# A change to a kernel

A Trainium2 kernel in Tile. Each change is traced through the code before it is run; then its result is given, and at the end why.

## The inputs

From the reference program:

~~~python
D_MODEL = 1024
BATCH = 1
SEQ = 1024
DEPTH = 1
D_MIX = D_MODEL
ATT_HEADS = 8
ATT_KV_HEADS = 2
ATT_HEAD_DIM = D_MIX // 16
ATT_WIDTH = ATT_HEADS * ATT_HEAD_DIM
ATT_KV_WIDTH = ATT_KV_HEADS * ATT_HEAD_DIM
WINDOW = 128
MLSTM_HEADS = 4
MLSTM_WIDTH = D_MIX - ATT_WIDTH
MLSTM_HEAD_DIM = MLSTM_WIDTH // MLSTM_HEADS
MLSTM_CHUNK = 64
QK_CONV_WIDTH = 4
IN_COLS = ATT_WIDTH + 2 * ATT_KV_WIDTH + 4 * MLSTM_WIDTH + 2 * MLSTM_HEADS
X_HEADS = 4
X_HEAD_DIM = D_MODEL // X_HEADS
MEM_LEN = 256
D_FF = 2816
FFN_CONV_WIDTH = 3
RMS_EPS = 1e-6
NEG_BIG = -1e30
kernel_name = 'hybrid_swa_mlstm_convffn_block'
_drawn_inputs = setup_inputs
def setup_inputs(seed: int = 0) -> dict:
    key = jax.random.key(seed)
    ks = jax.random.split(key, 22)
    f32 = jnp.float32
    def nrm(k, shape, scale):
        return jax.random.normal(k, shape, f32) * scale
    def gain(k, shape):
        return 1.0 + 0.02 * jax.random.normal(k, shape, f32)
    L = DEPTH
    f_bias = jnp.linspace(3.0, 6.0, MLSTM_HEADS, dtype=f32)
    return {
        'x': nrm(ks[0], (BATCH, SEQ, D_MODEL), 1.0),
        'mem': nrm(ks[1], (BATCH, MEM_LEN, D_MODEL), 1.0),
        'norm_mix_g': gain(ks[2], (L, D_MODEL)),
        'w_in': nrm(ks[3], (L, D_MODEL, IN_COLS), D_MODEL ** -0.5),
        'b_gate_if': jnp.concatenate(
            [nrm(ks[4], (L, MLSTM_HEADS), 0.1),
             f_bias[None] + nrm(ks[5], (L, MLSTM_HEADS), 0.1)], axis=-1),
        'conv_qk_w': nrm(ks[6], (L, QK_CONV_WIDTH, 2 * MLSTM_WIDTH), QK_CONV_WIDTH ** -0.5),
        'conv_qk_b': nrm(ks[7], (L, 2 * MLSTM_WIDTH), 0.02),
        'attn_sinks': nrm(ks[8], (L, ATT_HEADS), 0.5),
        'w_out': nrm(ks[9], (L, D_MIX, D_MODEL), D_MIX ** -0.5),
        'norm_xattn_g': gain(ks[10], (L, D_MODEL)),
        'norm_mem_g': gain(ks[11], (L, D_MODEL)),
        'wq_x': nrm(ks[12], (L, D_MODEL, X_HEADS * X_HEAD_DIM), D_MODEL ** -0.5),
        'wkv_x': nrm(ks[13], (L, D_MODEL, 2 * X_HEADS * X_HEAD_DIM), D_MODEL ** -0.5),
        'wo_x': nrm(ks[14], (L, X_HEADS * X_HEAD_DIM, D_MODEL), D_MODEL ** -0.5),
        'norm_ffn_g': gain(ks[15], (L, D_MODEL)),
        'w_up': nrm(ks[16], (L, D_MODEL, 2 * D_FF), D_MODEL ** -0.5),
        'conv_ffn_w': nrm(ks[17], (L, FFN_CONV_WIDTH, D_FF), FFN_CONV_WIDTH ** -0.5),
        'conv_ffn_b': nrm(ks[18], (L, D_FF), 0.02),
        'w_down': nrm(ks[19], (L, D_FF, D_MODEL), D_FF ** -0.5),
        'norm_final_g': gain(ks[20], (D_MODEL,)),
    }
def setup_inputs(seed=0):
    import zlib
    import numpy as np
    out = dict(_drawn_inputs(seed))
    spreads = {}
    factors = {'norm_mix_g': 7.131,
     'conv_qk_b': 42.356,
     'attn_sinks': 39.88,
     'norm_xattn_g': 8.0,
     'norm_mem_g': 8.0,
     'norm_ffn_g': 10.735,
     'conv_ffn_b': 30.078,
     'norm_final_g': 25.684}
    for name, (base, spread) in spreads.items():
        noise = np.random.default_rng([zlib.crc32(name.encode()), seed]).standard_normal(out[name].shape)
        drawn = base * np.exp(spread * noise) if base else spread * noise
        out[name] = jnp.asarray(drawn.astype(out[name].dtype))
    for name, factor in factors.items():
        out[name] = (out[name] * factor).astype(out[name].dtype)
    return out
~~~

## The kernel

This version passes the check below. Parts that the changes do not touch are left out, as marked.

~~~python
from contextlib import ExitStack
import concourse.bass as bass
import concourse.tile as tile
from concourse import mybir
from concourse.masks import make_identity
from concourse._compat import with_exitstack
F32 = mybir.dt.float32
F32R = mybir.dt.float32r
AF = mybir.ActivationFunctionType
ALU = mybir.AluOpType
AX = mybir.AxisListType
PSUM = bass.MemoryType.PSUM
DRAM = bass.MemoryType.DRAM
P = 128
S = 1024
D = 1024
KT = D // P
NB = S // P
HALF = 512
NM = 256
FF = 2816
NFF = FF // P
EPS = 1e-6
AH = 8
HD = 64
MH = 4
MD = 128
XH = 4
SLOT = 1024
WSLOT = 1024
NK = NFF // 2
PIECE = {"A11": 0, "S3": 1, "A12": 2, "A22": 3, "S1": 4, "S2": 5, "S4": 6}
class Pinned:
    on = False
    def __init__(self, tc, eng):
        self.tc, self.eng, self.last = tc, eng, None
    def __getattr__(self, name):
        f = getattr(self.eng, name)
        def call(*a, **k):
            ins = f(*a, **k)
            if Pinned.on:
                self.tc.keep_in_program_order(ins)
                self.last = ins.ins
            return ins
        return call
# ... lines 46 to 51 left out
):
    nc = tc.nc
    V, A, G, T = [Pinned(tc, e) for e in (nc.vector, nc.scalar, nc.gpsimd, nc.tensor)]
    const = ctx.enter_context(tc.tile_pool(name="const", bufs=1))
    wpool = ctx.enter_context(tc.tile_pool(name="wpool", bufs=3))
    big = ctx.enter_context(tc.tile_pool(name="big", bufs=33, reuse_waits="tile"))
    scr = ctx.enter_context(tc.tile_pool(name="scr", bufs=1, space=DRAM))
    mm = ctx.enter_context(tc.tile_pool(name="mm", bufs=3, space=PSUM))
    sm = ctx.enter_context(tc.tile_pool(name="sm", bufs=5, space=PSUM))
    def slot(name, dt=F32, pool=None):
        return (pool or big).tile([P, SLOT], dt, tag="t", name=name)
    def full(name, dt=F32, pool=None):
        return slot(name, dt, pool)[:, :S]
    def ps_mm(name):
        return mm.tile([P, HALF], F32, tag="mm", name=name)
    def ps_sm(name):
        return sm.tile([P, HALF], F32, tag="sm", name=name)
    ident = const.tile([P, P], F32, name="ident")
    make_identity(nc, ident)
    ones = const.tile([P, P], F32, name="ones")
    V.memset(ones, 1.0)
    mhalf = const.tile([P, NB], F32, name="mhalf")
    V.memset(mhalf, -0.5)
    warm = const.tile([P, 1], F32, name="warm")
    A.activation(warm, ones[:, 0:1], AF.Square)
    vec = const.tile([P, 160], F32, name="vec")
    A.dma_start(vec, vectors)
    def col(i):
        return vec[:, i:i + 1]
    G_MIX, G_X, G_MEM, G_FFN, C_QK, B_QK, C_FF, B_FF = 0, 8, 16, 24, 32, 64, 72, 138
    bgate = const.tile([P, 8], F32, name="bgate")
    sink = const.tile([P, 8], F32, name="sink")
    nsink = const.tile([P, 8], F32, name="nsink")
    def small_vectors():
        nc.sync.dma_start(bgate, b_gate_if.partition_broadcast(P).rearrange("q o n -> q (o n)"))
        nc.sync.dma_start(sink, attn_sinks.partition_broadcast(P).rearrange("q o n -> q (o n)"))
    wi = [0]
    def load_w(views, width):
        wi[0] += 1
        raw = wpool.tile([P, WSLOT], F32, tag="raw", name=f"raw{wi[0]}")
        hi = wpool.tile([P, WSLOT], F32R, tag="ws", name=f"whi{wi[0]}", bufs=6)
        lo = wpool.tile([P, WSLOT], F32R, tag="ws", name=f"wlo{wi[0]}", bufs=6)
        for fn, src in views:
# ... lines 95 to 102 left out
    def w_cols(w, c0, n, k0=0, kn=KT):
        src = w[k0 * P:(k0 + kn) * P, c0:c0 + n].rearrange("(k p) c -> p k c", p=P)
        hi, lo = load_w([(lambda t: t.rearrange("p (k c) -> p k c", k=kn), src)], kn * n)
        return [t[:, :kn * n].rearrange("p (k c) -> p k c", k=kn) for t in (hi, lo)]
    def three(ps, whi, wlo, ahi, alo, first, last, wstat=True):
        if wstat:
            T.matmul(ps, lhsT=whi, rhs=ahi, start=first, stop=False)
            T.matmul(ps, lhsT=whi, rhs=alo, start=False, stop=False)
            return T.matmul(ps, lhsT=wlo, rhs=ahi, start=False, stop=last)
        else:
            T.matmul(ps, lhsT=ahi, rhs=whi, start=first, stop=False)
            T.matmul(ps, lhsT=ahi, rhs=wlo, start=False, stop=False)
            return T.matmul(ps, lhsT=alo, rhs=whi, start=False, stop=last)
# ... lines 116 to 130 left out
    def split_psum(ps, hi, lo, scale=None):
        if scale is None:
            A.copy(hi, ps)
            V.tensor_tensor(lo, ps, hi.bitcast(F32), op=ALU.subtract)
        else:
            A.activation(hi, ps, AF.Copy, scale=scale)
            V.scalar_tensor_tensor(lo, ps, scale, hi.bitcast(F32), op0=ALU.mult, op1=ALU.subtract)
    def split_full(src, name):
        hi, lo = full(name + "h", F32R), full(name + "l", F32R)
        A.copy(hi, src)
        V.tensor_tensor(lo, src, hi.bitcast(F32), op=ALU.subtract)
        return hi, lo
    def rstd_of(dst, src):
        G.tensor_scalar(dst, src, 1.0 / D, EPS, op0=ALU.mult, op1=ALU.add)
        n = dst.shape[1]
        G.tensor_tensor(dst, dst, mhalf[:, 0:1].broadcast_to([P, n]) if n > NB else mhalf[:, :n], op=ALU.pow)
    xT_d = xT.rearrange("(k p) t -> k p t", p=P)
    x1_d = scr.tile([KT, P, S], F32, name="x1_d")
    x2_d = scr.tile([S, D], F32, name="x2_d")
    pc_d = scr.tile([NFF // 2, 7, P, HALF], F32, name="pc_d")
    gate_d = scr.tile([8, S], F32, name="gate_d")
    r1 = const.tile([P, NB], F32, name="r1")
    hT = [(full(f"hh{k}", F32R), full(f"hl{k}", F32R)) for k in range(KT)]
    ssq = const.tile([P, NB], F32, name="ssq")
    xin = [[full(f"xin{hf}_{s}").rearrange("p (q t) -> p q t", q=2) for s in range(4)] for hf in range(2)]
    vraw = [full(f"vraw{s}")[:, :784].rearrange("p (k c) -> p k c", k=2) for s in range(4)]
    def load_x(hf, s):
        nc.sync.dma_start(xin[hf][s], xT_d[2 * s:2 * s + 2, :, hf * HALF:(hf + 1) * HALF].rearrange("k p t -> p k t"))
    Pinned.on = True
# ... lines 160 to 170 left out
    for _ in range(8):
# ... lines 172 to 174 left out
    def gained(hf, k):
        sl = slice(hf * HALF, (hf + 1) * HALF)
        split_psum(xin[hf][k // 2][:, k % 2, :], hT[k][0][:, sl], hT[k][1][:, sl], col(G_MIX + k))
    def squares(hf, s):
        src = xin[hf][s].rearrange("p q t -> p (q t)")
        if s == 0:
            A.activation(sqs[hf], src, AF.Square)
        else:
            t = wpool.tile([P, WSLOT], F32, tag="raw", name=f"sq1_{hf}_{s}")
            A.activation(t, src, AF.Square)
            V.tensor_tensor(sqs[hf], sqs[hf], t, op=ALU.add)
    def root_mean(hf):
        hs = slice(hf * 4, hf * 4 + 4)
        pr = ps_sm(f"pr1_{hf}")
        for i in range(4):
            for q in range(2):
                T.matmul(pr[:, i:i + 1], lhsT=sqs[hf][:, q * HALF + i * P:q * HALF + (i + 1) * P], rhs=ones[:, 0:1],
                         start=q == 0, stop=q == 1)
        V.tensor_copy(ssq[:, hs], pr[:, 0:4])
        rstd_of(r1[:, hs], ssq[:, hs])
    def root_rows(hf):
        dg = full(f"dg1_{hf}")[:, 0:HALF]
        pr = ps_sm(f"prbc{hf}")
        for i in range(4):
            sl = slice(i * P, (i + 1) * P)
            V.tensor_scalar(dg[:, sl], ident, r1[:, hf * 4 + i:hf * 4 + i + 1], None, op0=ALU.mult)
            T.matmul(pr[:, sl], lhsT=ones, rhs=dg[:, sl], start=True, stop=True)
        V.tensor_copy(rbc[:, hf * HALF:(hf + 1) * HALF], pr)
    vparts = []
    def first_weights(s):
        hi, lo = [full(f"v{q}{s}", F32R)[:, :784].rearrange("p (k c) -> p k c", k=2) for q in ("hi", "lo")]
        A.copy(hi, vraw[s])
        V.tensor_tensor(lo, vraw[s], hi.bitcast(F32), op=ALU.subtract)
        vparts.append((hi, lo))
    vs = full("vs").rearrange("p (i c) -> p i c", c=P)
    gat = const.tile([P, NB, 36], F32, name="gat")
# ... lines 211 to 213 left out
    va_last = const.tile([P, MH, 129], F32, name="va_last")
    G.memset(va_last[:, :, 128:129], 1.0)
    def value_tile(h):
        t = slot(f"va{h}")[:, :(NB - 1) * 129].rearrange("p (c d) -> p c d", c=NB - 1)
        G.memset(t[:, :, 128:129], 1.0)
        va[h] = [t[:, c, :] for c in range(NB - 1)] + [va_last[:, h, :]]
# ... lines 220 to 222 left out
    def first_values(hf, s):
        for k in (2 * s, 2 * s + 1):
            if k == KT - 1:
                root_mean(hf)
            whi, wlo = vparts[s]
            for i in range(4):
                if k == 0:
                    pvg[hf][i] = (ps_mm if hf == 0 and i < 3 else ps_sm)(f"pvg{hf}_{i}")
                sl = slice((hf * 4 + i) * P, (hf * 4 + i + 1) * P)
                three(pvg[hf][i][:, 0:392], whi[:, k % 2, :], wlo[:, k % 2, :], hT[k][0][:, sl], hT[k][1][:, sl],
                      k == 0, k == KT - 1, wstat=False)
    def keep_values(hf):
        for j, ps in enumerate(pvg[hf]):
            i = hf * 4 + j
            for h in (0, 1):
                A.activation(va[h][i][:, 0:128], ps[:, h * P:(h + 1) * P], AF.Copy, scale=r1[:, i:i + 1])
            V.tensor_scalar(vs[:, i, :], ps[:, 256:384], r1[:, i:i + 1], None, op0=ALU.mult)
            for q in range(2):
                V.scalar_tensor_tensor(gat[:, i, 32 * q:32 * q + 4], ps[:, 384 + 4 * q:388 + 4 * q], r1[:, i:i + 1],
                                       bgate[:, 4 * q:4 * q + 4], op0=ALU.mult, op1=ALU.add)
# ... lines 243 to 259 left out
    Pinned.on = False
# ... lines 261 to 264 left out
    with ExitStack() as actx:
        ap = actx.enter_context(tc.tile_pool(name="ap", bufs=1, reuse_waits="tile"))
        fg = gat[:, :, 32:36]
        e = const.tile([P, NB, 4], F32, name="e")
        V.scalar_tensor_tensor(e, fg, -1.0, fg, op0=ALU.mult, op1=ALU.max)
        A.activation(e, e, AF.Exp, scale=-1.0)
        z = const.tile([P, NB, 4], F32, name="z")
        V.tensor_scalar(z, e, 2.0, None, op0=ALU.add)
        V.reciprocal(z, z)
        V.tensor_tensor(z, z, e, op=ALU.mult)
        z2 = const.tile([P, NB, 4], F32, name="z2")
        V.tensor_tensor(z2, z, z, op=ALU.mult)
        pl = const.tile([P, NB, 4], F32, name="pl")
# ... lines 278 to 280 left out
        V.scalar_tensor_tensor(pl, pl, 1.0, z, op0=ALU.add, op1=ALU.mult)
        V.tensor_scalar(fg, fg, 0.0, None, op0=ALU.min)
        V.scalar_tensor_tensor(fg, pl, -2.0, fg, op0=ALU.mult, op1=ALU.add)
        tok = const.tile([P, NB, 36], F32, name="tok")
        def gate_rows():
# ... lines 286 to 305 left out
            mprev = const.tile([4, NB], F32, name="mprev")
# ... lines 307 to 315 left out
        def gate_columns(both):
            pg = ps_sm("pgt")
            for i in range(NB):
                T.transpose(pg[:, i * 36:(i + 1) * 36], both[:, i * P:(i + 1) * P], ident[0:36, 0:36])
            V.tensor_copy(tok.rearrange("p c h -> p (c h)"), pg[:, 0:NB * 36])
        bias8 = ap.tile([P, AH, 2 * P], F32, name="bias8")
# ... lines 322 to 331 left out
        for h in range(MH):
# ... lines 333 to 379 left out
            W = abc.rearrange("p (c t) -> p c t", t=P)
# ... lines 381 to 388 left out
            C = None
            for hf in range(2):
# ... lines 391 to 395 left out
                sc = ap.tile([P, HALF], F32, tag="w2", name=f"sc{h}_{hf}", bufs=8)
# ... lines 397 to 402 left out
                kt = ap.tile([P, HALF], F32, tag="w2", name=f"kt{h}_{hf}", bufs=8)
# ... lines 404 to 408 left out
                for ci in range(4):
# ... lines 410 to 416 left out
                    if c < NB - 1:
                        pu = pn[:, 256:385]
                        T.matmul(pu, lhsT=kt[:, cs], rhs=va[h][c], start=True, stop=True)
                        Cn = ap.tile([P, 129], F32, tag="C", name=f"C{h}_{c}", bufs=3)
# ... lines 421 to 425 left out
                        C = Cn
                    dn = ap.tile([P, 1], F32, tag="dn", name=f"dn{h}_{c}", bufs=4)
# ... lines 428 to 431 left out
                    ho = ap.tile([P, P], F32, tag="ho", name=f"ho{h}_{c}", bufs=3)
# ... lines 433 to 447 left out
        held, pos = None, [None]
        for j in range(4):
# ... lines 450 to 473 left out
            def scores(n0, j=j, qT=qT, skj=skj, nskj=nskj):
                lows = [0 if n else P for n in (n0, n0 + 1)]
                tag = f"{j}_{n0}"
                st = ap.tile([P, 24], F32, tag="st", name=f"st{tag}", bufs=4)
# ... lines 478 to 480 left out
                for g in range(2):
                    gs = slice(g * HD, (g + 1) * HD)
                    pss = ps_sm(f"ps{tag}_{g}").rearrange("p (b c) -> p b c", b=2)
                    sg_ = ap.tile([P, HALF], F32, tag="w2", name=f"sS{tag}_{g}", bufs=8)
# ... lines 485 to 506 left out
            def values(n0, got, j=j):
# ... lines 508 to 513 left out
                for g in range(2):
                    pt = ps_sm(f"pt{tag}_{g}").rearrange("p (b k c) -> p b k c", b=2, k=2)
                    pT = ap.tile([P, HALF], F32, tag="w2", name=f"pT{tag}_{g}", bufs=8)
# ... lines 517 to 551 left out
    ep = ectx.enter_context(tc.tile_pool(name="ep", bufs=6, reuse_waits="tile"))
# ... lines 553 to 555 left out
    for i in range(2):
# ... lines 557 to 559 left out
        rm = const.tile([P, 1], F32, name=f"rm{i}")
        A.activation(sq, t, AF.Square, accum_out=rm)
        rstd_of(rm, rm)
        A.activation(t, t, AF.Copy, scale=rm)
# ... lines 564 to 570 left out
    def split_gain(src, name, gain):
        hi, lo = full(name + "h", F32R), full(name + "l", F32R)
        for h0 in range(0, S, HALF):
            sl = slice(h0, h0 + HALF)
            split_psum(src[:, sl], hi[:, sl], lo[:, sl], gain)
        return hi, lo
    def residual_in(dram, ct, name, pool=None):
        t = full(name, pool=pool)
        nc.sync.dma_start(t, dram[ct])
        return t
    def square_sum(acc, src, first, spare=None):
        if first:
            A.activation(acc, src, AF.Square)
        else:
            t = full("sqt") if spare is None else spare
            w = src.shape[1]
            A.activation(t[:, :w], src, AF.Square)
            V.tensor_tensor(acc, acc, t[:, :w], op=ALU.add)
    def rstd_cols(acc, name):
        pr = ps_sm(f"pr_{name}")
        for i in range(NB):
            T.matmul(pr[:, i:i + 1], lhsT=acc[:, i * P:(i + 1) * P], rhs=ones[:, 0:1], start=True, stop=True)
        r = const.tile([P, NB], F32, name=f"r_{name}")
        V.tensor_copy(r, pr[:, 0:NB])
        rstd_of(r, r)
        return r
# ... lines 597 to 602 left out
    for ct in range(KT):
        c0 = ct * P
        views = []
        for j in range(4):
            for s_, r0 in ((0, HD * j), (HD, 256 + HD * j)):
                views.append((lambda t, j=j, s_=s_: t[s_:s_ + HD, j * P:(j + 1) * P], wout[r0:r0 + HD, c0:c0 + P]))
        views.append((lambda t: t.rearrange("p (k c) -> p k c", k=KT)[:, 4:8, :],
                      wout[512:1024, c0:c0 + P].rearrange("(k p) c -> p k c", p=P)))
        w = load_w(views, S)
# ... lines 612 to 617 left out
        A.dma_start(x1_d[ct], x1)
        late.append((ct, x1))
        if ct < 5 or ct == KT - 1:
            hx += [split_gain(t, f"hx{c}", col(G_X + c)) for c, t in late]
# ... lines 622 to 624 left out
        for ps, _, nn in dense_T(w_cols(wkv, ct * P, P), hmk, f"pkx{ct}", n=NM):
# ... lines 626 to 639 left out
    rxs = const.tile([P, NB], F32, name="rxs")
    V.tensor_scalar(rxs, rx, 1.0 / 16.0, None, op0=ALU.mult)
    nrxs = const.tile([P, NB], F32, name="nrxs")
    V.tensor_scalar(nrxs, rx, -1.0 / 16.0, None, op0=ALU.mult)
    oT = []
    held, at = None, [None]
    with tc.tile_pool(name="xp", bufs=3, reuse_waits="tile") as xp:
        for h in range(XH):
            qx = []
            for s_ in range(2):
                ct = 2 * h + s_
                hi, lo = full(f"qxh{ct}", F32R), full(f"qxl{ct}", F32R)
                for ps, h0, nn in dense_T(w_cols(wq_x[0], ct * P, P), hx, f"pqx{ct}"):
                    split_psum(ps, hi[:, h0:h0 + nn], lo[:, h0:h0 + nn])
                qx.append((hi, lo))
            if h < XH - 1:
                o2 = [full(f"ox{h}_{d}", pool=ep) for d in range(2)]
            else:
                for c in range(4):
                    oT[c] = split_full(oT[c], f"o{c}")
                o2 = [(full(f"o{2 * h + d}h", F32R), full(f"o{2 * h + d}l", F32R)) for d in range(2)]
            def scores(i0, h=h, qx=qx):
                tag = f"x{h}_{i0}"
                pss = ps_sm(f"ps{tag}").rearrange("p (i m) -> p i m", i=2)
                st = xp.tile([P, 8], F32, tag="st", name=f"st{tag}", bufs=4)
                mx, nm, sums, rd = [st[:, 2 * q:2 * q + 2] for q in range(4)]
                sS = xp.tile([P, 2, NM], F32, tag="sS", name=f"sS{tag}", bufs=3)
                for ii in range(2):
# ... lines 668 to 674 left out
                for ii in range(2):
                    A.activation(sS[:, ii, :], pss[:, ii, :], AF.Exp, bias=nm[:, ii:ii + 1],
                                 scale=rxs[:, i0 + ii:i0 + ii + 1], accum_out=sums[:, ii:ii + 1])
                V.reciprocal(rd, sums)
                for ii in range(2):
                    V.tensor_scalar(sS[:, ii, :], sS[:, ii, :], rd[:, ii:ii + 1], None, op0=ALU.mult)
                return tag, sS
            def values(i0, got, h=h, o2=o2):
# ... lines 683 to 693 left out
                if i0 % 4 == 2:
                    for d in range(2):
# ... lines 696 to 700 left out
                        if h < XH - 1:
                            A.copy(o2[d][:, sl], po)
                        else:
                            split_psum(po, o2[d][0][:, sl], o2[d][1][:, sl])
                    if hf and h == XH - 2:
                        for d in range(2):
                            oT[2 * h + d] = split_full(oT[2 * h + d], f"o{2 * h + d}")
            for i0 in range(0, NB, 2):
                got = scores(i0)
                if held is not None:
                    held()
                held = lambda i0=i0, got=got, f=values: f(i0, got)
            oT += o2
        held()
    os_ = oT
    ectx.close()
    cp = ctx.enter_context(tc.tile_pool(name="cp", bufs=8, reuse_waits="tile"))
    wup, wdn = w_up[0], w_down[0]
    def pair(name, pool=None):
        return full(name, pool=pool).rearrange("p (q t) -> p q t", q=2)
    def split_block(src, name):
        t = full(name, F32R)
        hi, lo = t[:, 0:HALF], t[:, HALF:S]
        A.copy(hi, src)
        V.tensor_tensor(lo, src, hi.bitcast(F32), op=ALU.subtract)
        return hi, lo
    hidden = []
    acts = {n: [None] * 4 for n in ("B11", "B21", "B22", "T1", "T2", "T3", "T4")}
    banks = [0]
    class Up:
        def __init__(self, f):
            self.f = f
            self.w, self.out = {}, {}
            if self.second is wpool:
                self.c1 = wpool.tile([P, WSLOT], F32, tag="raw", name=f"c1_{f}")
            else:
                self.c1 = full(f"c1_{f}", pool=self.second)
            self.load(self.c1, f * P)
        def load(self, t, c0):
            nc.sync.dma_start(t.rearrange("p (k c) -> p k c", k=KT),
                              wup[:, c0:c0 + P].rearrange("(k p) c -> p k c", p=P))
        def split(self, w, act):
            t = wpool.tile([P, WSLOT], F32R, tag="ws", name=f"w{self.f}_{act}", bufs=6)
            hi, lo = t[:, 0:HALF], t[:, HALF:S]
            A.copy(hi, w)
            V.tensor_tensor(lo, w, hi.bitcast(F32), op=ALU.subtract)
            self.w[act] = hi, lo
        def product(self, act):
            banks[0] += 1
            ps = (ps_mm if banks[0] % 8 < 3 else ps_sm)(f"pu{self.f}_{act}")
            hi, lo = self.w[act]
            for k in range(4):
                ks = slice(k * P, (k + 1) * P)
                three(ps, hi[:, ks], lo[:, ks], acts[act][k][0], acts[act][k][1], k == 0, k == 3)
            return ps
        def load_second(self):
            if self.second is wpool:
                self.c2 = wpool.tile([P, WSLOT], F32, tag="raw", name=f"c2_{self.f}")
            else:
                self.c2 = full(f"c2_{self.f}", pool=self.second)
            self.load(self.c2, FF + self.f * P)
        def sums(self, s12, s4):
            a11, a12 = self.c1[:, 0:HALF], self.c1[:, HALF:S]
            a21, a22 = self.c2[:, 0:HALF], self.c2[:, HALF:S]
            s1, s2, s3 = s12[:, 0, :], s12[:, 1, :], a21
            V.tensor_tensor(s1, a21, a22, op=ALU.add)
            V.tensor_tensor(s2, s1, a11, op=ALU.subtract)
            V.tensor_tensor(s4, a12, s2, op=ALU.subtract)
            V.tensor_tensor(s3, a11, a21, op=ALU.subtract)
            self.s = {"B22": s4, "T3": s3, "B11": a11, "B21": a12, "T1": s1, "T2": s2, "T4": a22}
        def ready(self, act):
            if act not in self.w:
                self.split(self.s[act], act)
        def multiply(self, act):
            self.ready(act)
            self.out[act] = self.product(act)
        def combine(self, act):
            ps = self.out[act]
            if act == "B22":
                self.u = full(f"fu{self.f}", pool=big if self.f < 3 else cp)
                A.copy(self.u[:, 0:HALF], ps)
            if act == "T3":
                self.c = pair(f"c{self.f}", big)
                A.copy(self.c[:, 1, :], ps)
            u12, u11, c22, c21 = self.u[:, 0:HALF], self.u[:, HALF:S], None, None
            if act != "B22":
                c22, c21 = [self.c[:, q, :] for q in range(2)]
            if act == "B11":
                A.copy(c22, ps)
            if act == "B21":
                V.tensor_tensor(u11, ps, c22, op=ALU.add)
            if act == "T2":
                V.tensor_tensor(c22, ps, c22, op=ALU.add)
                V.tensor_tensor(c21, c21, c22, op=ALU.add)
                V.tensor_tensor(u12, u12, c22, op=ALU.add)
                V.tensor_tensor(u12, self.out["T1"], u12, op=ALU.add)
                V.tensor_tensor(c22, self.out["T1"], c21, op=ALU.add)
            if act == "T4":
                V.tensor_tensor(c21, ps, c21, op=ALU.add)
                if 2 < self.f < NFF - 1:
                    self.end()
        def end(self):
            f, u = self.f, self.u
            acc = full(f"fa{f}", pool=cp)
            A.activation(acc, u, AF.Identity, scale=col(C_FF + 2 * NFF + f), bias=col(B_FF + f))
            for d in (1, 2):
                V.scalar_tensor_tensor(acc[:, d:], u[:, :S - d], col(C_FF + (2 - d) * NFF + f), acc[:, d:],
                                       op0=ALU.mult, op1=ALU.add)
            A.activation(acc, acc, AF.Silu)
            V.tensor_tensor(acc, acc, self.c.rearrange("p q t -> p (q t)"), op=ALU.mult)
            hidden.append(acc)
            if f % 2:
                self.hidden_sums(f // 2, *hidden[f - 1:f + 1])
        def hidden_sums(self, kp, a, b):
            queue = nc.sync if kp < NK - 1 else G
            a1, a2, b1, b2 = a[:, 0:HALF], a[:, HALF:S], b[:, 0:HALF], b[:, HALF:S]
            t = full(f"hs{kp}", pool=cp)
            s1, s2 = t[:, 0:HALF], t[:, HALF:S]
            def keep(q, n, src):
                queue.dma_start(pc_d[kp, q:q + n].rearrange("q p c -> p q c"), src.rearrange("p (q c) -> p q c", q=n))
            keep(PIECE["A12"], 2, b)
            V.tensor_tensor(s1, a2, b2, op=ALU.add)
            V.tensor_tensor(s2, s1, a1, op=ALU.subtract)
            keep(PIECE["S1"], 2, t)
            V.tensor_tensor(a2, a1, a2, op=ALU.subtract)
            keep(PIECE["A11"], 2, a)
            V.tensor_tensor(b1, b1, s2, op=ALU.subtract)
            keep(PIECE["S4"], 1, b1)
    ups = []
    s4s = {}
    def s4_tile(f):
        if f in (2, 3) or f % 2 == 0:
            s4s[f // 2] = pair(f"s4_{f}", cp if f == 3 else None)
        return s4s[f // 2][:, f % 2, :]
    xps = [[], []]
    rbs = []
    natural = None
    def normed(hf, k, q):
        t = xps[hf][k][:, q, :]
        V.scalar_tensor_tensor(t, t, col(G_FFN + k + 4 * q), rbs[hf], op0=ALU.mult, op1=ALU.mult)
        return t
    def rms_sums(hf, sqf):
        pr = ps_sm(f"prf{hf}")
        for i in range(4):
            T.matmul(pr[:, i:i + 1], lhsT=sqf[:, i * P:(i + 1) * P], rhs=ones[:, 0:1], start=True, stop=True)
        rf = const.tile([P, 4], F32, name=f"rf{hf}")
        V.tensor_copy(rf, pr[:, 0:4])
        rstd_of(rf, rf)
        return rf
    def rms_rows(hf, rf):
        dg = full(f"dgf{hf}")
        prb = ps_sm(f"prfb{hf}")
        for i in range(4):
            sl = slice(i * P, (i + 1) * P)
            A.activation(dg[:, sl], ident, AF.Copy, scale=rf[:, i:i + 1])
            T.matmul(prb[:, sl], lhsT=ones, rhs=dg[:, sl], start=True, stop=True)
        rbs.append(dg[:, HALF:S])
        A.copy(rbs[hf], prb)
    for hf in range(2):
        sl = slice(hf * HALF, (hf + 1) * HALF)
        sqf = pair(f"sqf{hf}")
        for k in range(4):
            xq = pair(f"x2_{hf}_{k}", cp)
            xps[hf].append(xq)
            nc.sync.dma_start(xq, x1_d.rearrange("(q k) p t -> k p q t", q=2)[k][:, :, sl])
            st = full(f"x2s{hf}_{k}").rearrange("p (q c) -> p q c", q=2)
            for q in range(2):
                ct = k + 4 * q
                whi, wlo = w_cols(wo_x[0], ct * P, P)
                last = hf == 1 and ct == KT - 1
                if last:
                    Pinned.on = True
                    for act in ("B22", "T3"):
                        ups[0].ready(act)
                ps = ps_mm(f"pyx{hf}_{ct}")
                for kk in range(KT):
                    mmi = three(ps, whi[:, kk, :], wlo[:, kk, :], os_[kk][0][:, sl], os_[kk][1][:, sl],
                                kk == 0, kk == KT - 1)
                    if kk == 1 and natural is not None:
                        with tc.issue_after(mmi.ins):
                            natural()
                if hf == 1 and ct == 0:
                    with tc.issue_after(mmi.ins):
                        rms_rows(0, rf)
                    for k_ in range(4):
                        b22 = normed(0, k_, 1)
                        acts["B22"][k_] = split_block(b22, f"B22_{k_}")
                        if k_ == 0:
                            t3 = pair("t3")
                        V.tensor_tensor(t3[:, k_ % 2, :], b22, normed(0, k_, 0), op=ALU.subtract)
                        acts["T3"][k_] = split_block(t3[:, k_ % 2, :], f"T3_{k_}")
                V.tensor_tensor(xq[:, q, :], ps, xq[:, q, :], op=ALU.add)
                square_sum(sqf[:, 0, :], xq[:, q, :], ct == 0, sqf[:, 1, :])
                if last:
                    ups[0].multiply("B22")
                    ups[1].sums(pair("s1"), s4_tile(1))
                def natural(hf=hf, k=k, q=q, ct=ct, sl=sl, src=xq[:, q, :], dst=st[:, q, :]):
                    pt = ps_sm(f"ptn{hf}_{k}_{q}")
                    for i in range(4):
                        T.transpose(pt[:, i * P:(i + 1) * P], src[:, i * P:(i + 1) * P], ident)
                    A.copy(dst, pt)
                    nc.sync.dma_start(x2_d[sl, ct * P:(ct + 1) * P].rearrange("(i p) c -> p i c", p=P),
                                      dst.rearrange("p (i c) -> p i c", c=P))
                if last:
                    natural()
            if hf and k == 1:
                Up.second = big
                for f in range(2):
                    ups.append(Up(f))
                    ups[f].load_second()
                ups[0].sums(pair("s0"), s4_tile(0))
                Up.second = wpool
        rf = rms_sums(hf, sqf[:, 0, :])
    u0, u1 = ups
    u0.combine("B22")
    u2 = Up(2)
    u2.load_second()
    ups.append(u2)
    u0.multiply("T3")
    u1.ready("B22")
    u1.multiply("B22")
    u2.sums(pair("s2"), s4_tile(2))
    rms_rows(1, rf)
    u0.combine("T3")
    u1.combine("B22")
    u1.ready("T3")
    u1.multiply("T3")
    u2.ready("B22")
    u1.combine("T3")
    u2.multiply("B22")
    u2.ready("T3")
    u2.combine("B22")
    u2.multiply("T3")
    b12, b22, b11, b21 = [[xps[hf][k][:, q, :] for k in range(4)] for hf in range(2) for q in range(2)]
    def block(name, make, between=(), pools=(None,) * 4):
        lows = []
        for k in range(5):
            if k < 4:
                src = make(k)
                t = full(f"{name}_{k}", F32R, pool=pools[k])
                hi, lo = t[:, 0:HALF], t[:, HALF:S]
                A.copy(hi, src)
                acts[name][k] = hi, lo
                lows.append((lo, src, hi))
            if k:
                lo, src, hi = lows[k - 1]
                V.tensor_tensor(lo, src, hi.bitcast(F32), op=ALU.subtract)
            if k < len(between):
                between[k]()
    def less(dst, a, b):
        def make(k):
            V.tensor_tensor(dst[k], a[k], b[k], op=ALU.subtract)
            return dst[k]
        return make
    three_ups = (u0, u1, u2)
    def ready(act):
        return [lambda u=u: u.ready(act) for u in three_ups]
    def all_of(act):
        for u in three_ups:
            u.multiply(act)
        for u in three_ups:
            u.combine(act)
    nothing = lambda: None
    block("B11", lambda k: normed(1, k, 0), [nothing, nothing] + ready("B11")[:2] + [lambda: u2.combine("T3")])
    all_of("B11")
    block("B21", lambda k: normed(1, k, 1), [nothing] + ready("B21"))
    all_of("B21")
    block("T1", less(b12, b12, b11), [nothing] + ready("T1"))
    all_of("T1")
    block("T2", less(b22, b22, b12), ready("T2"))
    for u in three_ups:
        u.multiply("T2")
    for u in three_ups:
        u.ready("T4")
    block("T4", less(b21, b21, b22), pools=(None, None, cp, cp))
    def ahead(f):
        u = Up(f)
        u.load_second()
        u.sums(pair(f"s{f}", cp if f == 3 else None), s4_tile(f))
        ups.append(u)
    for u in three_ups:
        u.combine("T2")
    for u in three_ups:
        u.multiply("T4")
    ahead(3)
    for act in ("B22", "T3"):
        ups[3].ready(act)
    for u in three_ups:
        u.combine("T4")
    Pinned.on = False
    for f in range(3, NFF):
        for act in ("B22", "T3"):
            ups[f].multiply(act)
            ups[f].combine(act)
        if f == 3:
            for u in three_ups:
                u.end()
        if f < NFF - 1:
            ahead(f + 1)
        for act in ("B11", "B21", "T1", "T2", "T4"):
            ups[f].multiply(act)
            ups[f].combine(act)
    xr_ = []
    for i in range(NB):
        xr_.append(full(f"x2n{i}"))
        nc.sync.dma_start(xr_[i], x2_d[i * P:(i + 1) * P, :])
    gfb = full("gfb")
    nc.sync.dma_start(gfb, norm_final_g.partition_broadcast(P))
    cols = [slice(0, HALF), slice(HALF, S)]
    U = [pair(f"U{i}") for i in range(2)]
    U = [U[i // 2][:, i % 2, :] for i in range(4)]
    kept = {}
    def rows(kp, odd, h):
        k = 2 * kp + odd
        return wdn[k * P:(k + 1) * P, cols[h]]
    def step(name, piece, kp):
        raw = full(f"dr{name}_{kp}")
        b = raw[:, HALF:S]
# ... lines 1019 to 1021 left out
        if name in ("P5", "P7"):
            other = wpool.tile([P, WSLOT], F32, tag="raw", name=f"do{name}_{kp}")[:, 0:HALF]
            nc.sync.dma_start(other, rows(kp, 0, 1 if name == "P7" else 0))
            V.tensor_tensor(b, b, other, op=ALU.subtract)
        if name == "P6":
            V.tensor_tensor(b, b, kept[kp], op=ALU.subtract)
        if name == "P4":
            V.tensor_tensor(b, kept[kp], b, op=ALU.subtract)
        if name in ("P5", "P6"):
            kept[kp] = b
        ring = not (name == "P4" and kp < NK - 3 or name == "P1" and kp < 3)
        hi, lo = [wpool.tile([P, WSLOT], F32R, tag="ws", name=f"d{q}{name}_{kp}", bufs=6) if ring
                  else full(f"d{q}{name}_{kp}", F32R) for q in "hl"]
        A.copy(hi, raw)
        V.tensor_tensor(lo, raw, hi.bitcast(F32), op=ALU.subtract)
        return hi, lo
    def bank(name):
        banks[0] += 1
        return (ps_mm if banks[0] % 8 < 3 else ps_sm)(name)
    def along(ps, i, parts, kp):
        hi, lo = parts
        sl = slice(i * P, (i + 1) * P)
        three(ps, hi[:, HALF:S], lo[:, HALF:S], hi[:, sl], lo[:, sl], kp == 0, kp == NK - 1, wstat=False)
    todo = []
    def work(n):
        while todo and n:
            todo.pop(0)()
            n -= 1
    def multiply_all(name, piece):
        ps = [bank(f"pd{name}_{i}") for i in range(4)]
        n = -(-len(todo) // (NK - 2))
        for kp in range(NK):
            parts = step(name, piece, kp)
            if name == "P1" and kp == 2:
                ups[-1].end()
            for i in range(4):
                along(ps[i], i, parts, kp)
# ... lines 1059 to 1062 left out
    def later(f, *a):
        todo.append(lambda: f(*a))
    def add(i, h, src, op=ALU.add):
        x = xr_[i][:, cols[h]]
        V.tensor_tensor(x, x, src, op=op)
    ots, mss = {}, {}
    def half_done(i, h, early):
        if i not in ots:
            ots[i] = full(f"ot{i}", pool=cp), full(f"sq{i}", pool=cp)
            mss[i] = const.tile([P, 2], F32, name=f"ms{i}", tag="ms", bufs=8)
        ot, sq = ots[i]
        A.activation(sq[:, cols[h]], xr_[i][:, cols[h]], AF.Square, scale=D ** -0.5, accum_out=mss[i][:, h:h + 1])
        if early:
            G.tensor_scalar(mss[i][:, h:h + 1], mss[i][:, h:h + 1], EPS, None, op0=ALU.add)
            G.tensor_tensor(ot[:, cols[h]], xr_[i][:, cols[h]], gfb[:, cols[h]], op=ALU.mult)
    def root(i):
        ms = mss[i]
        G.tensor_tensor(ms[:, 0:1], ms[:, 1:2], ms[:, 0:1], op=ALU.add)
        G.tensor_tensor(ms[:, 0:1], ms[:, 0:1], mhalf[:, 0:1], op=ALU.pow)
    def finish(i, early):
        ot, r3 = ots[i][0], mss[i][:, 0:1]
        late = 1 - early
        V.scalar_tensor_tensor(ot[:, cols[late]], xr_[i][:, cols[late]], r3, gfb[:, cols[late]],
                               op0=ALU.mult, op1=ALU.mult)
        A.activation(ot[:, cols[early]], ot[:, cols[early]], AF.Copy, scale=r3)
        for h in (late, early):
            (A if h == early and i == NB - 1 else nc.sync).dma_start(
                out[0][i * P:(i + 1) * P, cols[h]], ot[:, cols[h]])
    for i, p1 in enumerate(multiply_all("P1", "A11")):
        later(A.copy, U[i], p1)
        later(add, i, 0, p1)
    for i, p2 in enumerate(multiply_all("P2", "A12")):
        later(add, i, 0, p2)
    for i, p5 in enumerate(multiply_all("P5", "S1")):
        later(add, i, 1, p5)
        later(add, 4 + i, 1, p5)
    for i, p6 in enumerate(multiply_all("P6", "S2")):
        later(lambda i, p: V.tensor_tensor(U[i], U[i], p, op=ALU.add), i, p6)
        later(add, i, 1, U[i])
    for i in range(4):
        later(add, 4 + i, 1, U[i])
        later(add, 4 + i, 0, U[i])
    for i, p3 in enumerate(multiply_all("P3", "S4")):
        later(add, i, 1, p3)
        later(half_done, i, 0, True)
        later(half_done, i, 1, False)
        later(root, i)
        later(finish, i, 0)
    for i, p7 in enumerate(multiply_all("P7", "S3")):
        later(add, 4 + i, 1, p7)
        later(add, 4 + i, 0, p7)
# ... lines 1114 to 1116 left out
    for kp in range(NK):
        parts.append(step("P4", "A22", kp))
        for i in range(2):
            along(ps[i], i, parts[kp], kp)
        work(2)
    work(-1)
    Pinned.on = True
    for i in range(4):
        if i > 1:
            for kp in range(NK):
                along(ps[i], i, parts[kp], kp)
        add(4 + i, 0, ps[i], ALU.subtract)
        half_done(4 + i, 0, False)
        root(4 + i)
        finish(4 + i, 1)
    Pinned.on = False
_OUTS = [((1, 1024, 1024), 'float32')]
def kernel(**inputs):
# ... lines 1135 to 1155 left out
    for name, v in ins.items():
        v = _np.ascontiguousarray(v)
        arrays[f"in_{name}_dram"] = v
        args.append(nc.dram_tensor(f"in_{name}_dram", v.shape, _mybir.dt.from_np(v.dtype), kind="ExternalInput").ap())
    for i, (shape, dtype) in enumerate(_OUTS):
        dt = _mybir.dt.from_np(_np.dtype(dtype))
        args.append(nc.dram_tensor(f"out_{i}_dram", shape, dt, kind="ExternalOutput").ap())
# ... lines 1163 to 1168 left out
~~~

## The check

Each version is built for the chip and then run in the instruction-level simulator with its race detector on. The run must end, and the outputs must be finite and agree with the reference within bounds. A version can fail by a data race, a semaphore race, a deadlock, NaN or inf, wrong values, a read of memory that it has not written, or a refusal by the build. The simulator fills memory that was never written with NaN and refuses most reads of bytes that still belong to an earlier tile. Tile gives a tile its slot at its first write; tiles of one tag take their slots in the order in which the code first writes them, while other ready work may be reordered; a deadlock over slots is found when the kernel is built.

## Change 1, to the kernel above

~~~diff
--- before.py
+++ after.py
@@ -739,12 +739,14 @@
         def load(self, t, c0):
             nc.sync.dma_start(t.rearrange("p (k c) -> p k c", k=KT),
                               wup[:, c0:c0 + P].rearrange("(k p) c -> p k c", p=P))
-        def split(self, w, act):
+        def split_high(self, w, act):
             t = wpool.tile([P, WSLOT], F32R, tag="ws", name=f"w{self.f}_{act}", bufs=6)
             hi, lo = t[:, 0:HALF], t[:, HALF:S]
             A.copy(hi, w)
-            V.tensor_tensor(lo, w, hi.bitcast(F32), op=ALU.subtract)
             self.w[act] = hi, lo
+            return lambda: V.tensor_tensor(lo, w, hi.bitcast(F32), op=ALU.subtract)
+        def split(self, w, act):
+            self.split_high(w, act)()
         def product(self, act):
             banks[0] += 1
             ps = (ps_mm if banks[0] % 8 < 3 else ps_sm)(f"pu{self.f}_{act}")
@@ -780,7 +782,7 @@
                 self.u = full(f"fu{self.f}", pool=big if self.f < 3 else cp)
                 A.copy(self.u[:, 0:HALF], ps)
             if act == "T3":
-                self.c = pair(f"c{self.f}", big)
+                self.c = pair(f"c{self.f}", big if self.f < NFF - 1 else cp)
                 A.copy(self.c[:, 1, :], ps)
             u12, u11, c22, c21 = self.u[:, 0:HALF], self.u[:, HALF:S], None, None
             if act != "B22":
@@ -912,94 +914,98 @@
                 Up.second = wpool
         rf = rms_sums(hf, sqf[:, 0, :])
     u0, u1 = ups
-    u0.combine("B22")
     u2 = Up(2)
     u2.load_second()
     ups.append(u2)
-    u0.multiply("T3")
-    u1.ready("B22")
-    u1.multiply("B22")
-    u2.sums(pair("s2"), s4_tile(2))
-    rms_rows(1, rf)
-    u0.combine("T3")
-    u1.combine("B22")
-    u1.ready("T3")
-    u1.multiply("T3")
-    u2.ready("B22")
-    u1.combine("T3")
-    u2.multiply("B22")
-    u2.ready("T3")
-    u2.combine("B22")
-    u2.multiply("T3")
     b12, b22, b11, b21 = [[xps[hf][k][:, q, :] for k in range(4)] for hf in range(2) for q in range(2)]
-    def block(name, make, between=(), pools=(None,) * 4):
-        lows = []
-        for k in range(5):
-            if k < 4:
-                src = make(k)
-                t = full(f"{name}_{k}", F32R, pool=pools[k])
-                hi, lo = t[:, 0:HALF], t[:, HALF:S]
-                A.copy(hi, src)
-                acts[name][k] = hi, lo
-                lows.append((lo, src, hi))
-            if k:
-                lo, src, hi = lows[k - 1]
-                V.tensor_tensor(lo, src, hi.bitcast(F32), op=ALU.subtract)
-            if k < len(between):
-                between[k]()
+    queue = []
+    def later_on(f, *a):
+        queue.append(lambda: f(*a))
+    def step_on(lag=2):
+        while len(queue) > lag:
+            queue.pop(0)()
+    def weights(u, act):
+        later_on(u.split_high(u.s[act], act))
+        later_on(u.multiply, act)
+        step_on(3)
     def less(dst, a, b):
         def make(k):
             V.tensor_tensor(dst[k], a[k], b[k], op=ALU.subtract)
             return dst[k]
         return make
+    def block(name, make, pools=(None,) * 4):
+        for k in range(4):
+            src = make(k)
+            t = full(f"{name}_{k}", F32R, pool=pools[k])
+            hi, lo = t[:, 0:HALF], t[:, HALF:S]
+            A.copy(hi, src)
+            acts[name][k] = hi, lo
+            later_on(lambda lo=lo, src=src, hi=hi: V.tensor_tensor(lo, src, hi.bitcast(F32), op=ALU.subtract))
+            step_on()
     three_ups = (u0, u1, u2)
-    def ready(act):
-        return [lambda u=u: u.ready(act) for u in three_ups]
-    def all_of(act):
+    def combine(act):
         for u in three_ups:
-            u.multiply(act)
-        for u in three_ups:
-            u.combine(act)
-    nothing = lambda: None
-    block("B11", lambda k: normed(1, k, 0), [nothing, nothing] + ready("B11")[:2] + [lambda: u2.combine("T3")])
-    all_of("B11")
-    block("B21", lambda k: normed(1, k, 1), [nothing] + ready("B21"))
-    all_of("B21")
-    block("T1", less(b12, b12, b11), [nothing] + ready("T1"))
-    all_of("T1")
-    block("T2", less(b22, b22, b12), ready("T2"))
+            later_on(u.combine, act)
+    u0.multiply("T3")
+    weights(u1, "B22")
+    weights(u1, "T3")
+    u2.sums(pair("s2"), s4_tile(2))
+    u0.combine("B22")
+    rms_rows(1, rf)
+    weights(u2, "B22")
+    later_on(u0.combine, "T3")
+    weights(u2, "T3")
+    later_on(u1.combine, "B22")
+    block("B11", lambda k: normed(1, k, 0))
+    later_on(u1.combine, "T3")
+    weights(u0, "B11")
+    later_on(u2.combine, "B22")
+    for u in (u1, u2):
+        weights(u, "B11")
+    later_on(u2.combine, "T3")
+    block("B21", lambda k: normed(1, k, 1))
     for u in three_ups:
-        u.multiply("T2")
+        weights(u, "B21")
+    combine("B11")
+    block("T1", less(b12, b12, b11))
     for u in three_ups:
-        u.ready("T4")
+        weights(u, "T1")
+    combine("B21")
+    for u in three_ups:
+        later_on(u.split_high(u.s["T2"], "T2"))
+        step_on()
+    block("T2", less(b22, b22, b12))
+    for u in three_ups:
+        later_on(u.multiply, "T2")
     block("T4", less(b21, b21, b22), pools=(None, None, cp, cp))
+    for u in three_ups:
+        weights(u, "T4")
+    later_on(u0.combine, "T2")
     def ahead(f):
         u = Up(f)
         u.load_second()
         u.sums(pair(f"s{f}", cp if f == 3 else None), s4_tile(f))
         ups.append(u)
-    for u in three_ups:
-        u.combine("T2")
-    for u in three_ups:
-        u.multiply("T4")
+    step_on(0)
     ahead(3)
     for act in ("B22", "T3"):
         ups[3].ready(act)
-    for u in three_ups:
-        u.combine("T4")
+    for act in ("T2", "T4"):
+        for u in three_ups:
+            if (u.f, act) != (0, "T2"):
+                u.combine(act)
     Pinned.on = False
     for f in range(3, NFF):
         for act in ("B22", "T3"):
             ups[f].multiply(act)
             ups[f].combine(act)
-        if f == 3:
-            for u in three_ups:
-                u.end()
         if f < NFF - 1:
             ahead(f + 1)
-        for act in ("B11", "B21", "T1", "T2", "T4"):
+        for n, act in enumerate(("B11", "B21", "T1", "T2", "T4")):
             ups[f].multiply(act)
             ups[f].combine(act)
+            if f == 3 and n in (0, 2, 3):
+                three_ups[n - n // 2].end()
     xr_ = []
     for i in range(NB):
         xr_.append(full(f"x2n{i}"))
~~~

### Trace

1. The hunks in order.
 - `split` becomes `split_high` (A.copy to `hi`, returns a closure for the V subtraction) plus a wrapper. It touches the `ws` ring, bufs=6.
 - `self.c` for f = 21 moves from `big` to `cp`.
 - `u0.combine("B22")` and the pinned prelude are replaced by a FIFO `queue` with `later_on`, `step_on`, `weights`.
 - `block` queues its low halves.
 - The order of multiplies and combines for `three_ups` changes. The T4 weight splits move from before `block("T4", ...)` to after it.
 - `ahead(3)` now runs after `step_on(0)`, and the combines of T2/T4 follow it.
 - The three `end()` calls move into f == 3's loop after n = 0, 2, 3. Touched throughout: `big` (tag `t`, bufs=33), `cp`, PSUM `mm` (3) and `sm` (5).

2. The closures. `later_on(u.split_high(u.s[act], act))` runs the A.copy at once and queues the low half. The next entry is `u.multiply`. The queue is FIFO, so each weight's low half is traced before its product, and `self.w[act]` is already set, so `ready` does nothing. `hi`, `lo`, `w` are locals of one call, and the lambda in `block` binds its values by default arguments. The `n - n // 2` indices give 0, 1, 2 for n = 0, 2, 3, so all three ups end once each. Names and indices are right.

3. Could a queued low half read a source overwritten in place? `less(b21, b21, b22)` overwrites what B21's low halves read. At the end of `block("B21")` two lows remain queued; `weights(u0,"B21")` leaves [LB3, L0, M0], and `weights(u1,"B21")` pops LB3. T4 starts much later. b12's low halves (T1) are not followed by another write to b12. That question closes on the FIFO trips.

4. PSUM. Products are numbered by `banks[0]`; n % 8 < 3 goes to `mm`. #1 u0 B22 and #2 u0 T3 are mm; #3 to #7 sm (u1 B22, u1 T3, u2 B22, u2 T3, u0 B11); #8, #9, #10 mm; #11 to #15 sm; #16 to #18 mm (T2); #19 to #21 sm (T4). Walking the pops, #11 takes #3's slot after u1's B22 combine has been popped, and #15 takes #7's after `u0.combine("B11")`. At #21 the sm slots hold #13, #14, #15 (the T1 products) and #19, #20. The slot it needs is freed by `u0.combine("T2")`, queued just behind it. That combine runs on V and needs #13 and #16, neither of which follows #21 on TensorE, so with each engine holding its own order there is no cycle here.

5. The `ws` ring. At most three multiplies wait in the queue, and the T2 multiplies are popped in trips 0 and 1 of `block("T4")`, before any T4 weight copy. No copy reaches a seventh live tile.

6. Now `big`: 33 slots, all with tag "t". Which tiles live long? `acts` of every kind are read by `ups[f].multiply` for f = 3 to 21, so each block tile stays. `fu0` to `fu2` (`big if self.f < 3`) and `c0` to `c2` live until `end()`. u0 and u1 were made under `Up.second = big`, so their `c1` and `c2` are there too; u2's are in `wpool`.

7. Counting at the blocks.
 - Before B21 is finished: acts B22, T3, B11, B21 = 16; c1 and c2 of u0, u1 = 4; s0, s1, s2 = 3; fu and c = 6; dgf1 = 1. Total 30. The s4 tiles are already free after the B22 low halves.
 - dgf1 ends with B21's last `normed`. `c1_0` and `c1_1` end with L0 and L1 of B21, both traced before `block("T1")`. 27 remain, and T1's four make 31.
 - T2: s0 is freed by L0T2 before the block, s1 by the pop in trip 0, s2 by the pop in trip 1. The four tiles end at 16 + 8 acts = 24, plus fu and c = 6, plus `c2_0` and `c2_1` = 2. Total 32.

8. Then `block("T4", less(b21, b21, b22), pools=(None, None, cp, cp))`. T4_0 takes slot 33. T4_1 also goes to `big`: that is the 34th. Is any of the 32 releasable by then? The 24 act tiles are read by u3 and later. The fu and c tiles are read by the T2 and T4 combines and by `end()`. `c2_0` and `c2_1` hold `"T4": a22`, read by `u.split_high(u.s["T4"], "T4")`.

9. Where is that read? In `for u in three_ups: weights(u, "T4")`, after the block. In the previous code `u.ready("T4")` for all three stood before `block("T4", ...)`, so `c2_0` and `c2_1` were free and the block ended at 32. In `big`, the removed loop carried exactly those two releases.

10. Can the scheduler take the weight copies first? T4_1's first write is `A.copy(hi, src)`, and the copies reading `c2_0` and `c2_1` are `A.copy(hi, w)` in `split_high`. Both go through `A`, a `Pinned` engine, with `Pinned.on` True from the last `wo_x` tile until after the T4 combines. So `tc.keep_in_program_order(ins)` holds the T4_1 copy ahead of w0_T4's copy. The cycle: T4_1's copy waits for a `big` slot; the nearest candidate `c2_0` is released only after w0_T4's copy and its V low half; that copy waits behind T4_1's copy on ScalarE. The other candidates need T4 products (which need T4_1) or code later still.

11. Check of the count against an overlooked release. `xps` tiles are in `cp`, so they neither help nor hurt. `t3`, `sqf1`, `x2s1_3`, `dgf0` and the `oT` pairs are counted as gone already, the generous assumption. `s4_tile(3)` and `s3` are in `cp`. `block` draws one slot per k, with `hi` and `lo` as halves of it. The total of 34 against 33 stands, as a minimum.

12. Remaining places. `ahead(3)` uses raw slots after u2's low halves have been popped by `step_on(0)`. The end calls after n = 0, 2, 3 come after all three T4 combines. Moving c21 to `cp` concerns only the tail. Operands are the same kinds as before: ScalarE copies and VectorE subtractions, with a PSUM tile as one input of a combine. No new fault is met there before step 10.

13. Weighing: values, ordering and PSUM follow through, but the `big` pool is one slot short at T4_1 under a pinned ScalarE order, on every schedule that keeps that order. Tile should find the slot deadlock when the kernel is built. The doubt left is the exact slot count, short by only one. The forecast is a deadlock.

Verdict before the run: it deadlocks (chance of passing: 8 in 100).

### Result

The version deadlocked.

~~~text
DeadlockException: Deadlock detected!
Tile c1_4_7297 (needed by I-7298, InstDMACopy from kernel.py::740) is waiting for a slot of tag 'raw' of pool 'wpool' (bufs=3); all of that tag's slots are held by c1_3_7238, c2_2_6799, c2_3_7240.
Tile T4_1_7160 (needed by I-7161, InstTensorCopy from kernel.py::40) is waiting for a slot of tag 't' of pool 'big' (bufs=33); all of that tag's slots are held by B11_0_6884, B11_1_6903, B11_2_6908, B11_3_6912, B21_0_6943, B21_1_6973, B21_2_6978, B21_3_6982, B22_0_6409, B22_1_6419, B22_2_6428, B22_3_6437, T1_0_7009, T1_1_7041, T1_2_7045, T1_3_7049, T2_0_7113, T2_1_7117, T2_2_7121, T2_3_7125, T3_0_6415, T3_1_6424, T3_2_6433, T3_3_6442, T4_0_7129, c0_6886, c1_6921, c2_0_6575, c2_1_6579, c2_6975, fu0_6825, fu1_6905, fu2_6939.
If the tiles on a line above must be live at the same time, raise bufs= for their tag or give some of them another tag.
  line 1169, in kernel: with _tile.TileContext(nc) as tc:
~~~

## Trying a fix

Steps 8 to 10 found this fault: `T4_1_7160` is the 34th tile, and `c2_0_6575` and `c2_1_6579` among the 33 holders are the two awaiting the late T4 splits. `c1_4_7297` follows from it: `c2_2_6799`, one of its three `raw` holders, awaits the same loop.

~~~diff
--- before.py
+++ after.py
@@ -978,7 +978,10 @@
     for u in three_ups:
         later_on(u.multiply, "T2")
+    for u in three_ups:
+        later_on(u.split_high(u.s["T4"], "T4"))
+        step_on()
     block("T4", less(b21, b21, b22), pools=(None, None, cp, cp))
     for u in three_ups:
-        weights(u, "T4")
+        later_on(u.multiply, "T4")
     later_on(u0.combine, "T2")
     def ahead(f):
~~~

The queue releases `c2_0` before the block and `c2_1` in trip 0, so `big` ends the block at 32 of 33. Three T2 and three T4 weights fill the six `ws` slots, T1's products being queued earlier; product order is unchanged. The remaining risk lies in the later `end()` calls: `c3` takes slot 33, and `s4` and `s4_4` must wait for `u0.end()`, which unpinned order permits. A pass is likely. Chance of passing: 84 in 100.

The patched version passed the check.

The run confirms that splitting the T4 weights ahead of `block("T4", ...)` ends the slot deadlock, and that the later `end()` calls raise no second one in this check; the patched version was not run on a chip. The patch cures the fault. It gives up the change's late placing of the T4 splits between the block and the T4 products; the queue stays. No other printed place needs mending.

## Why change 1 failed

A slot is freed only after its tile's last access, here a read, and on a pinned engine a copy that waits for a slot holds back each later copy, its own releaser too if that is one of them. The rule comes from the code and from the order in which Tile gives out slots. Before the change, `u.ready("T4")` stood ahead of the block and protected these lines; the patched version restores that order through the queue.

On a chip. The build stops while the instructions are being ordered, so no program exists and nothing reaches a chip.

The trace in hindsight. Steps 7 to 10 decided it, and they hold on a recount of the tiles and the queue trips. Step 1 is loose in saying that the T2/T4 combines follow `ahead(3)`: `later_on(u0.combine, "T2")` runs in `step_on(0)` before it. Step 12 ties the raw slots of `ahead(3)` to u2's low halves being popped, but the message shows `c1_3` and `c2_3` already placed while u2's T4 split is pending: the sync loads are not pinned. The trace did not foresee the 'raw' line. The message settles step 13's doubt about the slot count, and the pass of the patched version bears out the forecast's cause. The trace named no second fault, and the run showed none.

To carry over. When a change moves the last read of a tile past a block that takes new slots of the same tag on a pinned engine, recount the live tiles at each new first write, and check whether the releasing read now stands behind that write.
